# A change to a kernel

A Trainium2 kernel in raw Bass. Each change is traced through the code before it is run; then its result is given, and at the end why.

## The inputs

From the reference program:

~~~python
D_MODEL = 1024
BATCH = 1
SEQ = 512
DEPTH = 1
GDN_HEADS = 8
GDN_DK = 128
GDN_DV = 128
SSD_HEADS = 16
SSD_HEADDIM = 64
SSD_GROUPS = 2
SSD_STATE = 128
CONV_K = 4
CHUNK = 64
D_FF = 2816
FFN_CONV_K = 3
EPS = 1e-6
GDN_QK = GDN_HEADS * GDN_DK
GDN_V = GDN_HEADS * GDN_DV
SSD_D = SSD_HEADS * SSD_HEADDIM
SSD_BC = SSD_GROUPS * SSD_STATE
SSD_HPG = SSD_HEADS // SSD_GROUPS
MIX_WIDTH = GDN_V + SSD_D
GDN_CONV_CH = 2 * GDN_QK + GDN_V
SSD_CONV_CH = SSD_D + 2 * SSD_BC
IN_SPLITS = (GDN_QK, GDN_QK, GDN_V, GDN_V, GDN_HEADS, GDN_HEADS,
             SSD_D, SSD_D, SSD_BC, SSD_BC, SSD_HEADS)
D_IN_PROJ = sum(IN_SPLITS)
DEPTH_2 = 2
Q_BLOCK = 128
NORM_EPS = 1e-6
SB_HEADS = 8
SB_HEAD_DIM = 64
SB_WIDTH = SB_HEADS * SB_HEAD_DIM
POOL_WINDOWS = (2, 4, 8, 16)
POOL_GROUPS = len(POOL_WINDOWS)
POOL_WIDTH = D_MODEL - SB_WIDTH
POOL_GROUP_DIM = POOL_WIDTH // POOL_GROUPS
EVEN_IN_WIDTH = 3 * SB_WIDTH + POOL_WIDTH
EVEN_MIX_WIDTH = SB_WIDTH + POOL_WIDTH
GLA_HEADS = 4
def setup_inputs(seed=0):
    out = dict(first_inputs(seed))
    for name, value in second_inputs(seed + 1).items():
        if name != "x":
            out[name + "_2"] = value
    return out
def setup_inputs(seed=0):
    import zlib
    import numpy as np
    out = dict(_drawn_inputs(seed))
    spreads = {}
    factors = {'ffn_conv_b': 2.775,
     'mix_norm_even_2': 5.283,
     'sb_q_gain_2': 8.0,
     'sb_k_gain_2': 8.0,
     'mix_norm_odd_2': 4.386,
     'gla_b_a_2': 26.933,
     'gla_o_gain_2': 23.639,
     'ffn_norm_2': 4.37,
     'ffn_conv_b_2': 8.0}
    for name, (base, spread) in spreads.items():
        noise = np.random.default_rng([zlib.crc32(name.encode()), seed]).standard_normal(out[name].shape)
        drawn = base * np.exp(spread * noise) if base else spread * noise
        out[name] = __import__('jax').numpy.asarray(drawn.astype(out[name].dtype))
    for name, factor in factors.items():
        out[name] = (out[name] * factor).astype(out[name].dtype)
    return out
~~~

## The kernel

This version passes the check below. Parts that the changes do not touch are left out, as marked.

~~~python
from contextlib import ExitStack
import numpy as np
import concourse.bass as bass
from concourse import mybir
F32 = mybir.dt.float32
F32R = mybir.dt.float32r
ALU = mybir.AluOpType
ACT = mybir.ActivationFunctionType
P = 128
S = 512
D = 1024
KD = D // P
# ... lines 13 to 20 left out
def at(base, i, per):
    return base if i is None else base + per * i
# ... lines 23 to 28 left out
def columns():
    c = Columns()
    for name, n in (("eps", 1), ("g_pre_mix", 8), ("g_post_mix", 8), ("g_pre_ffn", 8), ("g_post_ffn", 8),
# ... lines 32 to 34 left out
                    ("rows", 48), ("pool_count", 64)):
        c.add(name, n)
    return c
def program(nc, x_in, w8, w11, par_in, cst_in, small_in, out, plan):
    cols = columns()
    ctx = ExitStack()
    with ctx:
# ... lines 42 to 125 left out
        def split_hi(act, u, i, per, kt, first=None, behind=SPLIT):
            hi = whi[u % SPLIT] if first is None else first[0]
            act.wait_ge(raw_in[u % RAW], at(16 * (u // RAW + 1), i, 16 * per // RAW))
            if u >= SPLIT and first is None:
                act.wait_ge(unit_done, at(u - behind + 1, i, per))
            nc.scalar.activation(hi[:, 0:kt * P], raw[u % RAW][:, 0:kt * P], ACT.Copy).then_inc(w_hi_ready, 1)
        def split_lo(dve, u, i, per, kt, first=None, behind=SPLIT):
            hi, lo = (whi[u % SPLIT], wlo[u % SPLIT]) if first is None else first
# ... lines 134 to 151 left out
        def fan(pe, c, hi, lo, ready, after=None):
            u0, n = c["u"], c["fan"]
            w = [c["first"][j] if j < 2 else (whi[(u0 + j) % SPLIT], wlo[(u0 + j) % SPLIT]) for j in range(n)]
# ... lines 155 to 166 left out
        def multiply(pe, u, t, i, per, per_t, kt, hi, lo, start=True, stop=True, ready=None, part=None, c=None):
# ... lines 168 to 220 left out
        def later_act(act, c, gain, made):
# ... lines 222 to 225 left out
            next_splits(split_hi, act, c["next"])
# ... lines 227 to 247 left out
        def tail_act(act, c, gain, made):
            ahead_act(act, c, gain, made, KD - 1)
            last_splits(split_hi, act, c["next"]["u"] + 1, 3, KD, c["next"]["first"])
            next_splits(split_hi, act, c["next"])
# ... lines 252 to 285 left out
        def post_dve(dve, c, y, gain, later, later_gain):
# ... lines 287 to 298 left out
            next_splits(split_lo, dve, later["next"])
# ... lines 300 to 306 left out
        def up_act(act, c):
            u0, t0, p0 = c["u"], c["t"], c["pair"]
            def body(g, i):
                def n(base, per):
                    return at(base + per * g, i, per)
# ... lines 312 to 333 left out
        def up_dve(dve, c):
            u0, t0 = c["u"], c["t"]
            def body(g, i):
                def n(base, per):
                    return at(base + per * g, i, per)
# ... lines 339 to 354 left out
        def up_pool(pool, c):
            t0, p0 = c["t"], c["pair"]
            def body(g, i):
                def n(base, per):
                    return at(base + per * g, i, per)
# ... lines 360 to 386 left out
        def back_pe(pe, c, kt, units, hi, lo, ready, square=False, first=None):
            u0, t0 = c["u"], c["t"]
            per = 4 // units
            def body(g, i):
                for j in range(4):
# ... lines 392 to 397 left out
                    if first and g == 0 and j == 0:
                        first()
# ... lines 400 to 468 left out
        def gla_act(act, c):
            u0, t0 = c["u"], c["t"]
            def read(j, out, func=ACT.Copy, scale=1.0, rows=P):
# ... lines 472 to 475 left out
                nc.scalar.activation(out, accum(c, j)[0:rows, :], func, scale=scale).then_inc(acc_read, 1)
# ... lines 477 to 490 left out
            read(0, gla_low[0:16, :], rows=16)
# ... lines 492 to 703 left out
        def span(kb):
            return slice(kb * P, S)
# ... lines 706 to 883 left out
        def sb_pe(pe, c):
# ... lines 885 to 899 left out
            def scores(h):
                i, r = h // 2, slice(HD * (h % 2), HD * (h % 2) + HD)
# ... lines 902 to 931 left out
            def values(i):
# ... lines 933 to 935 left out
                for kb in range(4):
                    for j in range(2):
                        h, r = 2 * i + j, slice(HD * j, HD * j + HD)
# ... lines 939 to 977 left out
        NC, NH = S // P, 8
# ... lines 979 to 1003 left out
        def head_of(table, cols_, base, h):
            v = table[:, base:base + NC * cols_].rearrange("p (c n) -> p c n", c=NC)
# ... lines 1006 to 1013 left out
        def tables_act(act):
            nc.scalar.activation(t_neg[:, :], col("rows", 24, 24), ACT.Exp).then_inc(a_steps, 1)
# ... lines 1016 to 1032 left out
        def tables_dve(dve):
# ... lines 1034 to 1036 left out
            nc.vector.tensor_tensor(arg[:, :, 8:32], ps[:, :, 8:32],
                                    col("rows", 0, 24).unsqueeze(1).to_broadcast([P, NC, 24]), ALU.add).then_inc(a_dve, 1)
# ... lines 1039 to 1064 left out
            return place(name, n * S, FREE + k * TILE)
        c_tap, c_step, c_silu = sem("l_tap_ready"), sem("l_conv_step"), sem("l_silu_ready")
        def tap_act(act, c, cv):
            nc.scalar.activation(cv.out, acc[(c["t"] + cv.unit) % 2][:, :], ACT.Identity, scale=par[:, cv.col + 3:cv.col + 4],
                                 bias=par[:, cv.col + 4:cv.col + 5]).then_inc(c_tap, 1)
        def tap_dve(dve, c, cv, b):
            a, o = acc[(c["t"] + cv.unit) % 2], cv.out
            if b == 1:
                dve.wait_ge(c_tap, cv.m + 1)
            else:
                dve.wait_ge(c_step, 2 * cv.m + b - 1)
            nc.vector.scalar_tensor_tensor(out=o[:, b:S], in0=a[:, 0:S - b], scalar=par[:, cv.col + 3 - b:cv.col + 4 - b],
                                           in1=o[:, b:S], op0=ALU.mult, op1=ALU.add
                                           ).then_inc(acc_read if b == 3 else c_step, 1)
        class Conv:
            def __init__(self, out, unit, col0, m):
                self.out, self.unit, self.col, self.m = out, unit, col0, m
        AM, QK, QD, KN = (at_tile("l_" + n, 8 + 8 * k, 8) for k, n in enumerate(("am", "qk", "qd", "kn")))
        conv_q, conv_k = [at_tile(f"l_q{j}", 40 + j) for j in range(2)], [at_tile(f"l_k{j}", 42 + j) for j in range(2)]
        l_sq, l_rs = [at_tile(f"l_sq{j}", 44 + j) for j in range(2)], [at_tile(f"l_rs{j}", 46 + j) for j in range(2)]
        l_qn, l_gb, l_e, l_eu, l_eg = (at_tile("l_" + n, 3 + k) for k, n in enumerate(("qn", "gb", "e", "eu", "eg")))
        l_blk, l_tmp, l_inv = at_tile("l_blk", 0, 2), at_tile("l_tmp", 2), small
        conv_v, l_z = at_tile("l_v", 40), [at_tile(f"l_z{j}", 42 + 2 * j) for j in range(2)]
        l_xt = [at_tile(f"l_xt{j}", k) for j, k in enumerate((45, 41, 43))]
        l_x, l_m, l_yt, l_small, l_t, l_vb, l_kd = (at_tile("l_" + n, k) for n, k in (
            ("x", 46), ("m", 47), ("yt", 5), ("small", 6), ("t", 7), ("vb", 3), ("kd", 4)))
        l_ors = place("l_ors", S, tab0 + (664 * 4 + LINE - 1) // LINE * LINE)
        l_r, l_state = l_small[:, 0:P], l_small[:, 3 * P:4 * P]
        l_vn = [l_small[:, P:2 * P], l_small[:, 2 * P:3 * P]]
        PLANE = P * P + P
        a_dram = nc.dram_tensor("a_dram", [NH, NC * PLANE], F32, kind="Internal")
        x_dram, xt_dram = (nc.dram_tensor(n, [NH, NC * PLANE], F32, kind="Internal") for n in ("x_dram", "xt_dram"))
        def dram_head(t, h):
# ... lines 1098 to 1104 stand in the diff
            return Conv(conv_k[h % 2][:, :], 2 + 2 * h, cols.start["conv"] + 15 * h + 5, 2 * h + 1)
        def v_conv(h):
            return Conv(conv_v[:, :], 17 + 2 * h, cols.start["conv"] + 15 * h + 10, 2 * NH + h)
        def s_conv(j):
            return Conv(tile(conv_out, j), 33 + j, cols.start["ssd_conv"] + 5 * j, 3 * NH + j)
        s_step, s_sq, s_rs, s_e, s_egb = (sem("l_" + n) for n in (
            "prep_act_step", "qk_squared", "qk_rs", "decay_ready", "egb_ready"))
        p_sum, p_prod = sem("l_qk_summed"), sem("l_products_done")
        GCB, KK, SCORES = 1, 2, 3
        c_n, c_a, c_qk = (sem("l_" + n) for n in ("qk_normed", "a_ready", "scores_ready"))
        g_gb, g_eu, g_qd = (sem("l_" + n) for n in ("gb_ready", "decay_masked", "qd_ready"))
        a_stored, blk_in, z_filled, x_spread, x_in_ = (sem("l_" + n) for n in (
            "a_stored", "blocks_in", "zeros_stored", "inverses_stored", "x_in"))
        xt_in = [sem(f"l_xt_in{j}") for j in range(3)]
        g_zero, c_inv = sem("l_zero_ready"), sem("l_inverse_step")
        s_v, s_yt, s_vn, s_sqo, s_oln, s_ors = (sem("l_" + n) for n in (
            "v_silu", "yt_copied", "vn_copied", "o_squared", "o_ln", "o_rs"))
        p_vt, p_kt, p_yt, p_xyt, p_xy, p_p1, p_vn, p_s, p_o, p_osum = (sem("l_" + n) for n in (
            "v_turned", "k_turned", "yt_done", "xyt_done", "xy_done", "p1_done", "vn_done", "s_done", "o_done", "o_summed"))
        c_vb, c_kd, c_xt, c_x, c_r, c_st, c_t = (sem("l_" + n) for n in (
            "vb_ready", "kd_ready", "xt_updated", "x_updated", "r_ready", "state_ready", "t_ready"))
        g_m, g_o = sem("l_mask_ready"), sem("l_o_ready")
        def prep_act(act, c):
            u0, t0 = c["u"], c["t"]
            def rms(p, i):
                k = 1 - i
                act.wait_ge(p_sum, 2 * p + k + 1)
                if p:
                    act.wait_ge(c_n, 2 * p - 1 + i)
                nc.scalar.activation(l_rs[k][:, :], bank[k][:, :], ACT.Ln, bias=col("eps")).then_inc(s_step, 1)
                act.wait_ge(s_step, 8 * p + i + 3)
                nc.scalar.activation(l_rs[k][:, :], l_rs[k][:, :], ACT.Exp, scale=-0.5).then_inc(s_rs, 1)
            act.wait_ge(unit_done, u0 + 2)
# ... lines 1138 to 1158 left out
                act.wait_ge(unit_done, u0 + 2 * h + 2)
                if h >= 2:
                    act.wait_ge(c_n, 2 * h - 2)
                tap_act(act, c, q_conv(h) if h < NH else v_conv(0))
                split_hi(act, u0 + 3 + 2 * h, None, 0, KD)
                log_exp(act)
                rms(p, 0)
                rms(p, 1)
                act.wait_ge(p_prod, 3 * p + GCB)
                if p:
                    act.wait_ge(c_a, p)
                    act.wait_ge(g_eu, p)
                else:
                    act.wait_ge(a_steps, 8)
                for k in range(NC):
                    nc.scalar.activation(chunk(l_e, k), chunk(bank[2], k), ACT.Abs,
                                         bias=head_col(t_negsum, 8 * k, p)).then_inc(s_step, 1)
                act.wait_ge(s_step, 8 * p + 8)
                nc.scalar.activation(l_e[:, :], l_e[:, :], ACT.Exp, scale=-1.0).then_inc(s_e, 1)
                if p:
                    act.wait_ge(g_qd, p)
                nc.scalar.activation(l_eg[:, :], bank[2][:, :], ACT.Exp).then_inc(s_egb, 1)
        def decayed_dve(dve, p):
            dve.wait_ge(p_prod, 3 * p + KK)
            dve.wait_ge(s_e, p + 1)
            if p == 0:
                dve.wait_ge(a_steps, 8)
            for k in range(NC):
                last = nc.vector.scalar_tensor_tensor(out=chunk(tile(AM, p), k), in0=chunk(bank[3], k),
                                                      scalar=head_col(t_beta, 8 * k, p), in1=chunk(l_e, k),
                                                      op0=ALU.mult, op1=ALU.mult)
            last.then_inc(c_a, 1)
            dve.wait_ge(p_prod, 3 * p + SCORES)
# ... lines 1192 to 1203 stand in the diff
                if j:
                    dve.wait_ge(c_inv, base + 2 * j)
                nc.vector.tensor_tensor(t, a[:, j + 1:32, j:j + 1].to_broadcast([n, m, j + 1]),
                                        x[:, j:j + 1, 0:j + 1].to_broadcast([n, m, j + 1]), ALU.mult).then_inc(c_inv, 1)
                dve.wait_ge(c_inv, base + 2 * j + 1)
                nc.vector.tensor_tensor(x[:, j + 1:32, 0:j + 1], x[:, j + 1:32, 0:j + 1], t, ALU.subtract).then_inc(c_inv, 1)
# ... lines 1210 to 1216 stand in the diff
            tables_dve(dve)
            for b in (1, 2, 3):
                tap_dve(dve, c, q_conv(0), b)
            split_lo(dve, u0 + 3, None, 0, KD)
            softplus_dve(dve)
            for h in range(1, NH + 1):
                p = h - 1
                for b in (1, 2, 3):
                    tap_dve(dve, c, k_conv(p), b)
                split_lo(dve, u0 + 2 + 2 * h, None, 0, KD)
                if p == 0:
                    beta_exp_dve(dve)
# ... lines 1229 to 1235 stand in the diff
                dve.wait_ge(s_rs, 2 * p + 1)
                nc.vector.tensor_tensor(tile(KN, p), conv_k[p % 2][:, :], l_rs[1][:, :], ALU.mult).then_inc(c_n, 1)
                dve.wait_ge(s_rs, 2 * p + 2)
                if p:
                    dve.wait_ge(p_prod, 3 * (p - 1) + SCORES)
                    dve.wait_ge(g_qd, p)
# ... lines 1242 to 1248 stand in the diff
            nc.gpsimd.tensor_tensor(by_chunk(l_gb), head_of(t_ld, 24, 0, h), each_chunk(ones), ALU.mult).then_inc(g_gb, 1)
        def prep_pool(pool, c):
            nc.gpsimd.memset(l_inv[:, :], 0.0).then_inc(g_zero, 1)
            pool.wait_ge(a_dve, 4)
            decays_pool(pool, 0)
            for p in range(NH):
                pool.wait_ge(s_e, p + 1)
                if p:
                    pool.wait_ge(c_qk, p)
                nc.gpsimd.tensor_tensor(by_chunk(l_eu), by_chunk(l_e), each_chunk(upper), ALU.mult).then_inc(g_eu, 1)
                if p < NH - 1:
                    decays_pool(pool, p + 1)
                pool.wait_ge(s_egb, p + 1)
                pool.wait_ge(c_n, 2 * p + 2)
                nc.gpsimd.tensor_tensor(tile(QD, p), l_qn[:, :], l_eg[:, :], ALU.mult).then_inc(g_qd, 1)
                if p == 2:
                    pool.wait_ge(g_zero, 1)
                    pool.wait_ge(z_filled, 32 * NH)
                    nc.gpsimd.memset(l_inv[:, 0:1024:33], 1.0).then_inc(g_zero, 1)
        def four(out, lhs, rhs):
            for k in range(NC):
                last = nc.tensor.matmul(chunk(out, k), chunk(lhs, k), rhs if rhs is upper else chunk(rhs, k), start=True, stop=True)
            return last
        def products(pe, p):
            pe.wait_ge(c_n, 2 * p + 1)
            if p:
                pe.wait_ge(c_qk, p)
            four(bank[3], tile(KN, p), tile(KN, p)).then_inc(p_prod, 1)
            pe.wait_ge(c_n, 2 * p + 2)
            four(bank[4], tile(KN, p), l_qn).then_inc(p_prod, 1)
        def prep_pe(pe, c):
            def unit(n, part=None):
                multiply(pe, c["u"] + n, c["t"] + n, None, 0, 0, KD, HH, HL, part=part)
# ... lines 1282 to 1333 left out
        def heads_act(act, c):
# ... lines 1335 to 1345 left out
            for h in range(NH):
# ... lines 1347 to 1350 left out
                else:
                    act.wait_ge(x_spread, 32 * NH)
# ... lines 1353 to 1356 left out
                    o_rms_act(act, h - 1)
                if h < NH - 1:
                    yt_act(act, h + 1, 5)
                vn(h, 1)
                if h < NH - 1:
                    v_act(act, c, h + 1)
                vn(h, 2)
                if h < NH - 1:
                    z_act(act, c, h + 1)
                else:
                    act.wait_ge(unit_done, u0 + 35)
                    tap_act(act, c, s_conv(1))
                split_hi(act, u0 + 22 + 2 * h, None, 0, KD)
                if h < NH - 1:
                    yt_act(act, h + 1, 6)
                vn(h, 3)
                if h < NH - 1:
                    log_exp(act)
                act.wait_ge(p_o, h + 1)
                if h:
                    act.wait_ge(g_o, h)
                else:
                    act.wait_ge(g_qd, NH)
                nc.scalar.activation(l_t[:, :], bank[1 + h % 2][:, :], ACT.Square).then_inc(s_sqo, 1)
            act.wait_ge(unit_done, u0 + 36)
            tap_act(act, c, s_conv(2))
            split_hi(act, u0 + 37, None, 0, KD)
            log_exp(act)
            o_rms_act(act, NH - 1)
            for j in range(2):
                s_act(act, c, j)
            act.wait_ge(unit_done, u0 + 37)
            tap_act(act, c, s_conv(3))
# ... lines 1390 to 1396 stand in the diff
                dve.wait_ge(p_kt, h + 1)
                nc.vector.tensor_tensor(by_chunk(l_kd), by_chunk(bank[4]), head_of(t_exp, 24, 192, h), ALU.mult).then_inc(c_kd, 1)
            def vb(h):
                dve.wait_ge(p_vt, h + 1)
                if h == 0:
                    dve.wait_ge(g_qd, NH)
                else:
                    dve.wait_ge(c_r, 3 * h)
                nc.vector.tensor_tensor(by_chunk(l_vb), by_chunk(bank[3]), head_of(t_beta, 8, 0, h), ALU.mult).then_inc(c_vb, 1)
            def update(x, y, l, odd):
                x = half_blocks(x[:, :], l, odd)
                return nc.vector.tensor_tensor(x, x, y[:, 0:S // 2].rearrange("p (m b) -> p m b", b=1 << l), ALU.subtract)
            def xt(h, l):
                dve.wait_ge(p_xyt, 2 * h + l - 4)
                if l == 6:
                    dve.wait_ge(c_xt, 2 * h + 1)
                update(l_xt[h % 3], bank[5], l, 1).then_inc(c_xt, 1)
            def x(h):
                dve.wait_ge(p_xy, h + 1)
                update(l_x, bank[3], 5, 0).then_inc(c_x, 1)
            def state(h, k):
                dve.wait_ge(p_s, 3 * h + k + 1)
                if k == 0:
                    nc.vector.tensor_copy(l_state, bank[0][:, 2 * P:3 * P]).then_inc(c_st, 1)
                else:
                    dve.wait_ge(c_st, 3 * h + k)
                    nc.vector.scalar_tensor_tensor(out=l_state, in0=l_state, scalar=head_col(t_exp, 96 + 24 * k, h),
                                                   in1=bank[0][:, 2 * P:3 * P], op0=ALU.mult, op1=ALU.add).then_inc(c_st, 1)
            def rest(h, k):
                dve.wait_ge(p_p1, 3 * h + k)
                nc.vector.scalar_tensor_tensor(out=l_r, in0=bank[0][:, 0:P], scalar=head_col(t_nbe, 8 * k, h),
                                               in1=chunk(l_vb, k), op0=ALU.mult, op1=ALU.add).then_inc(c_r, 1)
            def normed(h):
                dve.wait_ge(s_ors, h + 1)
                nc.vector.scalar_tensor_tensor(out=l_t[:, :], in0=bank[1 + h % 2][:, :], scalar=col("gdn_norm"), in1=l_ors[:, :],
                                               op0=ALU.mult, op1=ALU.mult).then_inc(c_t, 1)
            decayed_dve(dve, NH - 1)
            dve.wait_ge(a_dve, 5)
# ... lines 1435 to 1444 stand in the diff
                state(h, 0)
                tap_dve(dve, c, cv, 1)
                if h:
                    normed(h - 1)
                rest(h, 1)
                tap_dve(dve, c, cv, 2)
                split_lo(dve, u0 + 21 + 2 * h, None, 0, KD)
                state(h, 1)
                tap_dve(dve, c, cv, 3)
                if more:
                    xt(h + 1, 5)
                rest(h, 2)
# ... lines 1457 to 1463 stand in the diff
                    vb(h + 1)
                else:
# ... lines 1466 to 1478 stand in the diff
            normed(NH - 1)
            for b in (1, 2, 3):
                tap_dve(dve, c, s_conv(3), b)
            split_lo(dve, u0 + 38, None, 0, KD)
        def heads_pool(pool, c):
            def mask(h, l):
                n = 2 * h + l - 5
                if n:
                    pool.wait_ge(p_yt, n)
                else:
                    pool.wait_ge(c_n, 2 * NH)
                pool.wait_ge(c_a, h + 1)
                nc.gpsimd.tensor_tensor(by_chunk(l_m), by_chunk(tile(AM, h)), each_chunk(level[l]), ALU.mult).then_inc(g_m, 1)
            def out(h):
                pool.wait_ge(c_t, h + 1)
# ... lines 1494 to 1503 stand in the diff
                if h < NH - 1:
                    mask(h + 1, 6)
                if h:
                    out(h - 1)
                if h < NH - 2:
                    mask(h + 2, 5)
            out(NH - 1)
        def heads_pe(pe, c):
            def unit(n, part):
                multiply(pe, c["u"] + n, c["t"] + n, None, 0, 0, KD, HH, HL, part=part)
            def blocks(out, lhs, rhs, l, odd):
                for k in range(NC):
                    last = nc.tensor.matmul(out[:, 64 * k:64 * k + 64].rearrange("p (m b) -> p m b", b=1 << l),
                                            chunk(lhs, k), half_blocks(chunk(rhs, k), l, odd), start=True, stop=True)
                return last
            def turn_k(h):
                if h:
                    pe.wait_ge(s_yt, 2 * h + 2)
                else:
                    pe.wait_ge(c_qk, NH)
                turn(pe, bank[4], tile(KN, h)).then_inc(p_kt, 1)
            def turn_v(h):
                pe.wait_ge(s_v, h + 1)
                if h:
                    pe.wait_ge(c_x, h + 1)
                else:
                    pe.wait_ge(c_a, NH)
                turn(pe, bank[3], conv_v).then_inc(p_vt, 1)
            def level_yt(h, l):
                pe.wait_ge(g_m, 2 * h + l - 4)
                if l == 5:
                    pe.wait_ge(xt_in[h % 3], 16 * (h // 3 + 1))
# ... lines 1536 to 1593 left out
                unit(a, 0)
                outputs(h, 0)
                if more:
                    level_yt(h + 1, 5)
                old_values(h, 1)
                unit(a, 1)
                new_values(h, 1)
                unit(a, 2)
                outputs(h, 1)
                if more:
                    level_xy(h + 1, 5)
                old_values(h, 2)
                unit(a, 3)
                new_values(h, 2)
                unit(b, 0)
                outputs(h, 2)
                if more:
                    level_yt(h + 1, 6)
                    turn_v(h + 1)
                old_values(h, 3)
                unit(b, 1)
                new_values(h, 3)
                unit(b, 2)
                outputs(h, 3)
                if more:
                    level_xy(h + 1, 6)
                    turn_k(h + 1)
                unit(b, 3)
                pe.wait_ge(s_sqo, h + 1)
                if more:
                    pe.wait_ge(c_vb, h + 2)
                nc.tensor.matmul(bank[3][:, :], ones, l_t[:, :], start=True, stop=True).then_inc(p_osum, 1)
            multiply(pe, c["u"] + 36, c["t"] + 36, None, 0, 0, KD, HH, HL)
# ... lines 1627 to 1646 stand in the diff
                elif h:
                    sp.wait_ge(c_n, 2 * NH)
                else:
                    sp.wait_ge(p_sum, 2 * NH)
                sp.dma_start(l_xt[h % 3][:, :].rearrange("p (c n) -> p c n", c=NC), dram_head(xt_dram, h)).then_inc(xt_in[h % 3], 16)
            def load_x(h):
                if h:
                    sp.wait_ge(p_xyt, 2 * h)
                else:
                    sp.wait_ge(c_n, 2 * NH)
                sp.dma_start(l_x[:, :].rearrange("p (c n) -> p c n", c=NC), dram_head(x_dram, h)).then_inc(x_in_, 16)
            for n, k in enumerate(place_of):
                u = c["u"] + n
                if u >= RAW:
                    sp.wait_ge(w_lo_ready, u - RAW + 1)
                sp.dma_start(raw[u % RAW][:, 0:KD * P], w8[c["w8"] + k:c["w8"] + k + 1, :, :].rearrange(
                    "a p c -> p (a c)")).then_inc(raw_in[u % RAW], 16)
                if n == 6:
                    sp.wait_ge(g_zero, 1)
# ... lines 1666 to 1672 stand in the diff
                    load_xt(0)
# ... lines 1674 to 1690 stand in the diff
        sd_x = [[tile(conv_out, 2), tile(conv_out, 3), tile(x_rest, 0), tile(x_rest, 1)],
                [tile(x_second, k) for k in range(4)]]
        sd_z, sd_btok, sd_xdt, sd_cbm, sd_xdd, sd_ytok, sd_t, sd_st = (at_tile("sd_" + n, k, m) for n, k, m in (
            ("z", 12, 4), ("btok", 16, 1), ("xdt", 17, 4), ("cbm", 25, 1), ("xdd", 26, 1), ("ytok", 27, 1), ("t", 28, 1),
            ("st", 29, 1)))
        sd_u, sd_e, sd_sq = ([at_tile(f"sd_{n}{j}", k + j) for j in range(2)] for n, k in (("u", 21), ("e", 23), ("sq", 30)))
        sd_sq += [at_tile(f"sd_sq{j}", 15 + j) for j in (2, 3)]
        d_u, d_xdd, d_scaled = sem("ssd_u_ready"), sem("ssd_xdd_ready"), sem("ssd_state_scaled")
        d_bt, d_cb, d_d, d_xt, d_yo, d_yd, d_s, d_yt, d_sum = (sem("ssd_" + n) for n in (
            "b_turned", "cb_done", "decay_done", "x_turned", "yoff_done", "ydiag_done", "state_done", "y_turned", "sum_done"))
        d_e, d_sq, d_ln, d_rs, d_zs = (sem("ssd_" + n) for n in ("exp_ready", "sq_ready", "ln_ready", "rs_ready", "z_silu"))
        d_btok, d_cbm, d_xdt, d_g, d_t, d_ytok, d_st, d_yf, d_yg, d_o = (sem("ssd_" + n) for n in (
            "btok_ready", "cbm_ready", "xdt_ready", "g_ready", "t_ready", "ytok_ready", "state_ready", "yf_ready",
            "gated", "o_ready"))
        def of_heads(table, col0, heads_, width):
            return table[:, col0:col0 + heads_].unsqueeze(2).to_broadcast([P, heads_, width])
        def by_head(t, heads_=8):
            return t[:, :].rearrange("p (h n) -> p h n", h=heads_)
        REST = [(sd_x[0][2], 4), (sd_x[0][3], 5)] + [(tile(sd_z, k), None) for k in range(4)] + [
            (sd_b[1], 6), (sd_c[1], 7)] + [(sd_x[1][k], 8 + k) for k in range(4)] + [
            (tile(sd_z, k), None) for k in range(4)]
        def unit_counts(c, k):
            return c["u"] + 37 + k, c["t"] + 37 + k, 24 + (REST[k][1] or 0)
        def rest_act(act, c, k):
            u, t, m = unit_counts(c, k)
            act.wait_ge(unit_done, u + 1)
            split_hi(act, u + 2, None, 0, KD)
            if REST[k][1]:
                w = cols.start["ssd_conv"] + 5 * REST[k][1]
                nc.scalar.activation(REST[k][0][:, :], acc[t % 2][:, :], ACT.Identity, scale=par[:, w + 3:w + 4],
                                     bias=par[:, w + 4:w + 5]).then_inc(c_tap, 1)
        def rest_dve(dve, c, k):
            u, t, m = unit_counts(c, k)
            o, a = REST[k][0], acc[t % 2]
# ... lines 1725 to 1741 left out
        def rest_pe(pe, c, k, part=None):
            u, t, _ = unit_counts(c, k)
            multiply(pe, u, t, None, 0, 0, KD, HH, HL, part=part)
        def ssd_act(act, c):
# ... lines 1746 to 1751 left out
            def chunks(g, first):
                log_exp(act)
                decays(4 * g)
                for k in range(NC):
                    if k < NC - 1:
                        decays(4 * g + k + 1)
                    rest_act(act, c, first + k)
# ... lines 1759 to 1762 left out
                for k in range(NC):
                    rest_silu(act, c, first + k, d_zs)
# ... lines 1765 to 1803 left out
        def ssd_dve(dve, c):
# ... lines 1805 to 1819 left out
            def chunks(g, first):
                masked(g, 0)
                steps(g, 0)
                for k in range(NC):
# ... lines 1824 to 1848 left out
                    rest_dve(dve, c, first + k)
# ... lines 1850 to 1918 left out
                            nc.gpsimd.tensor_tensor(by_head(sd_st), by_head(sd_st),
                                                    of_heads(t_exp, 96 + 24 * k + 8 + 8 * g, 8, 64), ALU.mult).then_inc(d_scaled, 1)
                    elif g == 0:
                        u_of(1, 0)
        def ssd_sums(pe, g):
            for k in range(4):
                pe.wait_ge(d_sq, 4 * g + k + 1)
                nc.tensor.matmul(bank[3][:, :], ones, sd_sq[k][:, :], start=k == 0, stop=k == 3).then_inc(d_sum, 1)
        def ssd_pe(pe, c):
            def decays(g, k):
                n = 4 * g + k
                for q in range(2):
                    pe.wait_ge(d_u, 2 * n + q + 1)
                    if n:
                        pe.wait_ge(d_e, 2 * (n - 1) + q + 1)
                    for j in range(4):
                        last = nc.tensor.matmul(chunk(bank[q], j), chunk(sd_u[q], j), upper, start=True, stop=True)
                    last.then_inc(d_d, 1)
            def start(g):
                pe.wait_ge(c_silu, 2 + 6 * g)
                if g:
                    pe.wait_ge(d_ytok, 4 * g)
                    pe.wait_ge(d_yf, 4 * g)
                turn(pe, bank[4], sd_b[g]).then_inc(d_bt, 1)
                for k in range(NC):
                    last = nc.tensor.matmul(chunk(bank[5], k), chunk(sd_b[g], k), chunk(sd_c[g], k), start=True, stop=True)
                last.then_inc(d_cb, 1)
                decays(g, 0)
            def chunks(g, first):
                for k in range(NC):
                    n = 4 * g + k
                    if k:
                        pe.wait_ge(d_st, 3 * g + k)
# ... lines 1952 to 1957 stand in the diff
                    for j in range(4):
                        last = nc.tensor.transpose(chunk(bank[2], j), chunk(sd_x[g][j], k), ident)
                    last.then_inc(d_xt, 1)
# ... lines 1961 to 1967 stand in the diff
                        nc.tensor.matmul(bank[3][:, :], chunk(sd_c[g], k), sd_st[:, :], start=True, stop=True).then_inc(d_yo, 1)
                    pe.wait_ge(d_xdt, n + 1)
                    pe.wait_ge(d_g, 2 * n + 2)
                    pe.wait_ge(d_btok, g + 1)
                    if n:
                        pe.wait_ge(d_ytok, n)
                    for j in range(8):
                        last = nc.tensor.matmul(bank[4][:, 64 * j:64 * j + 64], chunk(sd_e[j // 4], j % 4),
                                                tile(sd_xdt, k)[:, 64 * j:64 * j + 64], start=True, stop=True)
                    last.then_inc(d_yd, 1)
                    if k < NC - 1:
# ... lines 1979 to 1985 stand in the diff
                        last = nc.tensor.transpose(chunk(bank[5], j), chunk(sd_ytok, j), ident)
                    last.then_inc(d_yt, 1)
            rest_pe(pe, c, 0)
            rest_pe(pe, c, 1)
            start(0)
            chunks(0, 2)
            rest_pe(pe, c, 6)
            rest_pe(pe, c, 7)
            ssd_sums(pe, 0)
            for k in range(8, 11):
                rest_pe(pe, c, k)
            start(1)
            rest_pe(pe, c, 11)
            chunks(1, 12)
        MIX = [(m, 0) for m in range(4)] + [(m, 1) for m in range(4)] + [(m, h) for m in range(4, KD) for h in range(2)]
        total1 = place("total1", S, FREE + 22 * TILE)
        def mix_acc(c, k):
            return bank[k - 1] if k in (2, 3) else acc[(c["t"] + k) % 2]
        def mix_act(act, c):
            log_exp(act)
            for m, (k, h) in enumerate(MIX):
                u = c["u"] + m
                act.wait_ge(unit_done, u + 1)
                if h:
                    square(act, c, mix_acc(c, k)[:, :], k, sq1, total1)
                if m in (0, 1):
                    pass
                elif m < len(MIX) - 2:
                    split_hi(act, u + 2, None, 0, KD)
                else:
                    last_splits(split_hi, act, u + 2, m - len(MIX) + 4, KD, c["next_first"])
        def mix_dve(dve, c):
# ... lines 2018 to 2080 left out
        for at_, (kind, arg) in enumerate(plan):
            c = dict(n)
            if kind in SPARE:
                at0 = 8 * FIRST[plan[at_ - 2]]
                c["fan"] = 3 if plan[at_ - 1][0] == "post" else 2
                c["spare"], c["first"] = [bank[b] for b in SPARE[kind]], first_weights[at0]
                stages[-2][2]["next_first"] = first_weights[at0]
                n["norm"]["next"] = c
# ... lines 2089 to 2194 left out
        def _(dve):
            dve.wait_ge(params_in, 32)
            split_lo(dve, 0, None, 0, KD)
            for kind, arg, c, more in stages:
# ... lines 2199 to 2201 left out
                elif kind == "later":
                    later_low(dve, c, arg, KD - 1)
                    last_splits(split_lo, dve, c["next"]["u"] + 1, 3, KD, c["next"]["first"])
                    next_splits(split_lo, dve, c["next"])
# ... lines 2206 to 2286 left out
def kernel(**a):
# ... lines 2288 to 2313 left out
    put("rows", np.tile(np.concatenate([a[n] for n in ("gdn_dt_bias", "ssd_dt_bias", "gdn_a_log", "ssd_a_log")]), (P, 1)))
# ... lines 2315 to 2321 left out
    first = [np.concatenate([b_a, a_a, dt_s, np.zeros((D, P - 32), np.float32)], axis=1)]
    first += [tile_of(w, h) for h in range(8) for w in (q, k, v, z)]
    for g in range(2):
        first += [tile_of(b_s, g), tile_of(c_s, g)] + [tile_of(w, 4 * g + j) for w in (x_s, z_s) for j in range(4)]
# ... lines 2326 to 2330 left out
    w8 = [np.concatenate(first, axis=1), a["w_out"], pairs(a["w_up"]), np.concatenate(even, axis=1), even_out,
# ... lines 2332 to 2344 left out
~~~

## The check

Each version is built for the chip and then run in the instruction-level simulator with its race detector on. The run must end, and the outputs must be finite and agree with the reference within bounds. A version can fail by a data race, a semaphore race, a deadlock, NaN or inf, wrong values, a read of memory that it has not written, or a refusal by the build. The simulator fills memory that was never written with NaN and refuses most reads of bytes that still belong to an earlier tile.

## Change 1, to the kernel above

~~~diff
--- before.py
+++ after.py
@@ -1098,7 +1098,12 @@
             return bass.AP(t, h * NC * PLANE, [[P, P], [PLANE, NC], [1, P]])
         def dram_blocks(t, h):
             return bass.AP(t, h * NC * PLANE, [[PLANE // 4, 16], [P, 32], [1, 32]])
-        FIRST_BATCH = 4
+        BATCHES = ((0, 1, 2), (3, 4, 5), (6, 7))
+        BATCH_AT = (0, 64, 0)
+        def batch_rows(batch):
+            return slice(BATCH_AT[batch], BATCH_AT[batch] + 16 * len(BATCHES[batch]))
+        def heads_until(batch):
+            return BATCHES[batch][-1] + 1
         def q_conv(h):
             return Conv(conv_q[h % 2][:, :], 1 + 2 * h, cols.start["conv"] + 15 * h, 2 * h)
         def k_conv(h):
@@ -1192,12 +1197,12 @@
             dve.wait_ge(g_eu, p + 1)
             nc.vector.tensor_tensor(tile(QK, p), bank[4][:, :], l_eu[:, :], ALU.mult).then_inc(c_qk, 1)
         def inverse_dve(dve, batch, j0, j1):
-            n, rows, base = 16 * FIRST_BATCH, slice(0, 16 * FIRST_BATCH), 63 * batch
+            n, rows, base = 16 * len(BATCHES[batch]), batch_rows(batch), 63 * batch
             a = l_blk[rows, :].rearrange("p (i j) -> p i j", j=32)
             x = l_inv[rows, :].rearrange("p (i j) -> p i j", j=32)
             if j0 == 0:
-                dve.wait_ge(blk_in, 16 * FIRST_BATCH * (batch + 1))
-                dve.wait_ge(g_zero, 2 + 2 * batch)
+                dve.wait_ge(blk_in, 16 * heads_until(batch))
+                dve.wait_ge(g_zero, 4 if batch == 2 else 2)
             for j in range(j0, j1):
                 m = 31 - j
                 t = l_tmp[rows, 0:m * (j + 1)].rearrange("p (i c) -> p i c", c=j + 1)
@@ -1210,7 +1215,8 @@
             if j1 == 31:
                 dve.wait_ge(c_inv, base + 62)
                 nc.vector.tensor_copy(a, x.rearrange("p i j -> p j i")).then_inc(c_inv, 1)
-        INVERSE_A = {(5, 1): (0, 4), (6, 0): (4, 8), (6, 1): (8, 12), (7, 0): (12, 15), (7, 1): (15, 19), (8, 0): (19, 31)}
+        INVERSE_A = {(4, 1): (0, 0, 4), (5, 0): (0, 4, 8), (5, 1): (0, 8, 11), (6, 0): (0, 11, 14), (6, 1): (0, 14, 17),
+                     (7, 0): (0, 17, 20), (7, 1): (0, 20, 25), (8, 0): (0, 25, 31), (8, 1): (1, 0, 5)}
         def prep_dve(dve, c):
             u0 = c["u"]
             split_lo(dve, u0 + 2, None, 0, KD)
@@ -1229,7 +1235,7 @@
                 else:
                     decayed_dve(dve, p - 1)
                 if (h, 0) in INVERSE_A:
-                    inverse_dve(dve, 0, *INVERSE_A[h, 0])
+                    inverse_dve(dve, *INVERSE_A[h, 0])
                 for b in (1, 2, 3):
                     tap_dve(dve, c, q_conv(h) if h < NH else v_conv(0), b)
                 split_lo(dve, u0 + 3 + 2 * h, None, 0, KD)
@@ -1242,7 +1248,7 @@
                 nc.vector.scalar_tensor_tensor(out=l_qn[:, :], in0=conv_q[p % 2][:, :], scalar=P ** -0.5, in1=l_rs[0][:, :],
                                                op0=ALU.mult, op1=ALU.mult).then_inc(c_n, 1)
                 if (h, 1) in INVERSE_A:
-                    inverse_dve(dve, 0, *INVERSE_A[h, 1])
+                    inverse_dve(dve, *INVERSE_A[h, 1])
         def decays_pool(pool, h):
             if h:
                 pool.wait_ge(p_prod, 3 * (h - 1) + GCB)
@@ -1390,7 +1396,9 @@
             split_hi(act, u0 + 38, None, 0, KD)
             for j in (2, 3):
                 s_act(act, c, j)
-        INVERSE_B = {0: ((3, 7), (7, 11), (11, 15)), 1: ((15, 18), (18, 22), (22, 26)), 2: ((26, 31),)}
+        INVERSE_B = {0: ((1, 12, 15), (1, 15, 19), (1, 19, 23)), 1: ((1, 23, 27), (1, 27, 31), (2, 0, 5)),
+                     2: ((2, 5, 8), (2, 8, 12), (2, 12, 15)), 3: ((2, 15, 18), (2, 18, 22), (2, 22, 25)),
+                     4: ((2, 25, 31), None, None)}
         def heads_dve(dve, c):
             u0 = c["u"]
             def kd(h):
@@ -1435,10 +1443,11 @@
             split_lo(dve, u0 + 20, None, 0, KD)
             kd(0)
             vb(0)
+            inverse_dve(dve, 1, 5, 9)
             xt(0, 5)
             x(0)
             xt(0, 6)
-            inverse_dve(dve, 1, 0, 3)
+            inverse_dve(dve, 1, 9, 12)
             for h in range(NH):
                 more = h < NH - 1
                 cv = v_conv(h + 1) if more else s_conv(0)
@@ -1457,7 +1466,7 @@
                 if more:
                     x(h + 1)
                 if h in INVERSE_B:
-                    inverse_dve(dve, 1, *INVERSE_B[h][0])
+                    inverse_dve(dve, *INVERSE_B[h][0])
                 state(h, 2)
                 rest(h, 3)
                 if more:
@@ -1466,13 +1475,13 @@
                     for b in (1, 2, 3):
                         tap_dve(dve, c, s_conv(1), b)
                 split_lo(dve, u0 + 22 + 2 * h, None, 0, KD)
-                if h < 2:
-                    inverse_dve(dve, 1, *INVERSE_B[h][1])
+                if h < 4:
+                    inverse_dve(dve, *INVERSE_B[h][1])
                 if more:
                     xt(h + 1, 6)
                     kd(h + 1)
-                if h < 2:
-                    inverse_dve(dve, 1, *INVERSE_B[h][2])
+                if h < 4:
+                    inverse_dve(dve, *INVERSE_B[h][2])
             for b in (1, 2, 3):
                 tap_dve(dve, c, s_conv(2), b)
             split_lo(dve, u0 + 37, None, 0, KD)
@@ -1494,10 +1503,10 @@
                 pool.wait_ge(acc_read, c["t"] + 18 + 2 * h + 1)
                 nc.gpsimd.tensor_tensor(tile(O, h), l_t[:, :], l_z[h % 2][:, :], ALU.mult).then_inc(g_o, 1)
             mask(0, 5)
-            pool.wait_ge(x_spread, 32 * FIRST_BATCH)
-            nc.gpsimd.memset(l_inv[:, :], 0.0).then_inc(g_zero, 1)
+            pool.wait_ge(x_spread, 32 * heads_until(0))
+            nc.gpsimd.memset(l_inv[batch_rows(2), :], 0.0).then_inc(g_zero, 1)
             pool.wait_ge(g_zero, 3)
-            nc.gpsimd.memset(l_inv[:, 0:1024:33], 1.0).then_inc(g_zero, 1)
+            nc.gpsimd.memset(l_inv[batch_rows(2), 0:1024:33], 1.0).then_inc(g_zero, 1)
             mask(0, 6)
             mask(1, 5)
             for h in range(NH):
@@ -1627,20 +1636,22 @@
         def load_l1(sp, c):
             place_of = [0] + [4 * h + j for h in range(NH) for j in (1, 2)] + [3, 4, 7] + [
                 4 * h + j for k in range(NH - 2) for h, j in ((k + 1, 4), (k + 2, 3))] + [4 * (NH - 1) + 4] + list(range(33, 53))
+            def block_rows(h):
+                batch = next(b for b in range(3) if h in BATCHES[b])
+                first = BATCH_AT[batch] + 16 * BATCHES[batch].index(h)
+                return slice(first, first + 16)
             def store_a(h):
                 sp.wait_ge(c_a, h + 1)
                 sp.dma_start(dram_head(a_dram, h), tile(AM, h).rearrange("p (c n) -> p c n", c=NC)).then_inc(a_stored, 16)
                 sp.wait_ge(a_stored, 16 * (h + 1))
-                j = h % FIRST_BATCH
-                sp.dma_start(l_blk[16 * j:16 * j + 16, :], dram_blocks(a_dram, h)).then_inc(blk_in, 16)
+                sp.dma_start(l_blk[block_rows(h), :], dram_blocks(a_dram, h)).then_inc(blk_in, 16)
             def spread(batch):
                 sp.wait_ge(c_inv, 63 * (batch + 1))
                 sp.wait_ge(z_filled, 32 * NH)
-                for j in range(FIRST_BATCH):
-                    h, rows = FIRST_BATCH * batch + j, slice(16 * j, 16 * j + 16)
-                    sp.dma_start(dram_blocks(xt_dram, h), l_blk[rows, :]).then_inc(x_spread, 16)
-                    sp.dma_start(dram_blocks(x_dram, h), l_inv[rows, :]).then_inc(x_spread, 16)
-                sp.wait_ge(x_spread, 32 * FIRST_BATCH * (batch + 1))
+                for h in BATCHES[batch]:
+                    sp.dma_start(dram_blocks(xt_dram, h), l_blk[block_rows(h), :]).then_inc(x_spread, 16)
+                    sp.dma_start(dram_blocks(x_dram, h), l_inv[block_rows(h), :]).then_inc(x_spread, 16)
+                sp.wait_ge(x_spread, 32 * heads_until(batch))
             def load_xt(h):
                 if h >= 3:
                     sp.wait_ge(p_vn, 4 * (h - 3) + 4)
@@ -1666,7 +1677,7 @@
                     for t in (x_dram, xt_dram):
                         for h in range(NH):
                             sp.dma_start(dram_head(t, h), l_inv[:, 0:S].rearrange("p (c n) -> p c n", c=NC)).then_inc(z_filled, 16)
-                if n in (10, 12, 14, 16):
+                if n in range(10, 21, 2):
                     store_a((n - 10) // 2)
                 if n == 22:
                     spread(0)
@@ -1674,17 +1685,19 @@
                     load_x(0)
                     load_xt(1)
                     load_xt(2)
-                    for h in range(FIRST_BATCH, NH - 1):
-                        store_a(h)
+                    store_a(NH - 2)
                 if n == 24:
                     store_a(NH - 1)
                 if n in range(24, 37, 2):
                     h = (n - 24) // 2
-                    load_x(h + 1)
                     if h == 2:
                         spread(1)
-                        load_xt(4)
-                    if h + 3 < NH and h != 1:
+                        load_xt(3)
+                    if h == 5:
+                        spread(2)
+                        load_xt(6)
+                    load_x(h + 1)
+                    if 0 < h < NH - 3 and h + 3 not in (3, 6):
                         load_xt(h + 3)
         x_rest, b_c, x_second = at_tile("sd_x_rest", 4, 2), at_tile("sd_b_c", 6, 2), at_tile("sd_x_second", 8, 4)
         sd_b, sd_c = [tile(conv_out, 0), tile(b_c, 0)], [tile(conv_out, 1), tile(b_c, 1)]
@@ -1952,6 +1965,8 @@
                     else:
                         rest_pe(pe, c, first, 0)
                         rest_pe(pe, c, first, 1)
+                        if g:
+                            rest_pe(pe, c, first, 2)
                         pe.wait_ge(c_silu, 6 + 6 * g)
                         if g:
                             pe.wait_ge(d_xdt, 4)
@@ -1961,7 +1976,10 @@
                     if k:
                         rest_pe(pe, c, first + k, 0)
                         rest_pe(pe, c, first + k, 1)
-                    rest_pe(pe, c, first + k, 2)
+                    if k or g == 0:
+                        rest_pe(pe, c, first + k, 2)
+                    if k == 0:
+                        rest_pe(pe, c, first, 3)
                     if k:
                         if n > 1:
                             pe.wait_ge(d_t, 3 * g + k - 1)
@@ -1979,7 +1997,8 @@
                         pe.wait_ge(d_xdd, 3 * g + k + 1)
                         nc.tensor.matmul(bank[2][:, :], chunk(sd_btok, k), sd_xdd[:, :], start=True, stop=True).then_inc(d_s, 1)
                         decays(g, k + 1)
-                    rest_pe(pe, c, first + k, 3)
+                    if k:
+                        rest_pe(pe, c, first + k, 3)
                     pe.wait_ge(d_ytok, n + 1)
                     pe.wait_ge(d_yf, n) if n else pe.wait_ge(d_cbm, 1)
                     for j in range(4):
~~~

### Trace

1. The diff, hunk by hunk.
- `BATCHES` splits the eight heads 3/3/2. `BATCH_AT` puts them on `l_blk`/`l_inv` rows 0:48, 64:112 and 0:32.
- `inverse_dve` takes new rows, `base = 63 * batch`, `blk_in` thresholds 48/96/128 and `g_zero` thresholds 2/2/4.
- `INVERSE_A`, `INVERSE_B`, and the calls in `prep_dve` and `heads_dve` get a new schedule.
- `heads_pool` waits `x_spread` 96 and memsets only `l_inv[0:32]`.
- `load_l1` changes `block_rows`, stores six heads early, and uses three spreads and new `load_xt`/`load_x` places.
- `ssd_pe` moves parts of `rest_pe`.

2. Segment coverage.
- Batch 0 runs 0-4-8-11-14-17-20-25-31.
- Batch 1 runs 0-5 at (8,1), then 5-9, 9-12, 12-15, 15-19, 19-23, 23-27, 27-31.
- Batch 2 runs 0-5 (h=1), 5-8-12-15 (h=2), 15-18-22-25 (h=3), 25-31 (h=4).
- Each batch makes 62 increments plus one copy, 63 in all, so bases 0, 63 and 126 fit. At h=4 only index 0 is called, since `if h < 4` guards the `None` entries. Coverage closes.

3. Operands. Every operand of a batch starts on one partition, 0 or 64, with 48 or 32 rows, so two VectorE SBUF inputs never start in different quadrants. `l_tmp` uses the same rows. Legal.

4. Is `l_inv` ready for each batch? The first pool memsets cover all partitions and the diagonal, giving `g_zero` 2. Batch 1 uses rows 64:112, which nobody rewrites. Batch 2 waits `g_zero` 4. The pool's memset of rows 0:32 follows `pool.wait_ge(x_spread, 32 * heads_until(0))`, which is 96. `spread(1)` can raise `x_spread` further, but the end of `spread(0)` makes SP wait for 96 first, so only the first six DMAs can meet that wait. Closed.

5. Is `l_blk` safe to reload? `store_a(6)` writes rows 0:16 after `spread(0)` has waited `x_spread` 96, and `store_a(7)` writes rows 16:32 later still. Rows 64:112 are separate from batch 0. Closed.

6. `blk_in` for batch 0: can `wait_ge(blk_in, 48)` be met by head 3's DMA? The wait stands at (4,1). `store_a(3)` first does `sp.wait_ge(c_a, 4)`. The fourth `c_a` comes from `decayed_dve(dve, p - 1)` with p=4, at h=5, later on VectorE than the wait. So head 3's increments cannot exist yet, and 48 means heads 0, 1 and 2 only.

7. `blk_in` for batch 1: the wait for 96 stands at (8,1). `store_a(6)` waits `c_a` 7, and that increment comes from `decayed_dve(dve, 6)` at h=8, before (8,1). What else stands before `store_a(6)` at n=22?
- `spread(0)` needs `c_inv` 63, which segment (8,0) produces, also before (8,1).
- It also needs `z_filled`, and `x_spread` 96 from its own DMAs.
- `load_xt(0)` waits `p_sum` 16.
- `load_x(0)` and `load_xt(1)` wait `c_n` 16, incremented by the `l_qn` write just before (8,1).
- `a_stored` 112 is about stores into `a_dram`.

None of these comes after the VectorE wait, and none shows that head 5's `blk_in` DMA has completed. `store_a(5)` issues that DMA at n=20 and never waits for it.

8. Can other increments then meet the 96? Head 6's load adds 16 to the same `blk_in`. With heads 3 and 4 landed (80), part of head 5's sixteen plus part of head 6's sixteen can reach 96. The Trainium skill's DMA page says that completion is not FIFO per issuing engine, and that two in-flight DMAs sharing one semaphore let such a wait pass before the earlier has landed. Both are on the SP queue, which gives issue order only. The old code waited for 64 with only four DMAs possible, and for 128 as the grand total. The new wait at 96 has an unordered later increment. This is a semaphore race, with stale rows 96:112 of `l_blk` possible behind it.

9. Batch 2's 128 is the grand total of `blk_in`, so no later increment exists. Fine.

10. `load_xt` places, run by hand from n=24.
- h=0: no `load_xt`.
- h=1 (n=26): `0 < 1 < 5` and 4 is not in (3, 6), so `load_xt(4)`.
- h=2 (n=28): `spread(1)`, `load_xt(3)`, `load_x(3)`, `load_xt(5)`.
- h=3: 6 is excluded.
- h=4 (n=32): `load_xt(7)`.
- h=5 (n=34): `spread(2)`, `load_xt(6)`.

Head 4 belongs to batch 1 and is spread only at n=28, so its `xt_dram` is read at n=26 holding only the zero fill. Head 7 is likewise read at n=32 before `spread(2)`. The old `h != 1` had excluded the first.

11. Is that read ordered before the later write? `spread(1)` waits `c_inv` 126, `z_filled`, and `w_lo_ready` through the raw loads. `xt_in[1]` for head 4 is waited in `level_yt(4, 5)`, at PE h=3. None of the three depends on that. So the DMA read and the spread write of head 4's DRAM blocks are also unordered: a data race. The value loaded from an early read is finite and wrong, since its inverse blocks are zeros.

12. Deadlock? `load_xt(4)` waits `p_vn` 8, the end of head 1. Its weights run to about unit 24, already loaded by n=26. `load_x(2)` is issued before it. `spread(1)` needs VectorE at h=1, index 1. `spread(2)` needs h=4. No cycle shows in printed lines.

13. `ssd_pe`: at k=0 with g=1, parts 0, 1, 2 then 3 are issued. At k=0 with g=0, part 3 is issued earlier, right after part 2. At k>0 the order is 0, 1, 2, 3. Each part appears once. The inside of `multiply` is left out.

14. Weighing. Two faults stand. The wait at `blk_in` 96 is met first, at the end of `prep_dve`, and no printed wait orders head 6's increment against it. The early `load_xt(4)` and `load_xt(7)` come later, as an unordered DRAM read and write with wrong data behind them. The version should fail, most likely reported first as a semaphore race on `blk_in`, with a data race on `xt_dram` the next candidate.

Verdict before the run: it fails with a semaphore race (chance of passing: 4 in 100).

### Result

The version failed with a data race.

~~~text
RaceCondition: Single-core race (core 0)
WRITE(xt_dram) without proper synchronization with prior op READ(xt_dram) that updates l_xt_in1 to 32, but this WRITE only waited on l_xt_in1 >= 16. Both are SDMA packets (numbered per (queue, engine) ring, over the whole run, in the order their producers registered them): prior is packets on HWDGE queue of SP (qSPDynamicHW) engines 0,1,2,3,4,5,6,7,8,9,10,11,12,13,14,15 (#77 on engine 0); current is packets on HWDGE queue of SP (qSPDynamicHW) engines 0,1,2,3,4,5,6,7,8,9,10,11,12,13,14,15 (#82 on engine 0): the two DMAs spray these bytes over their engines differently (or the simulator does not [cut]
Prior Instruction I-331 :  SP DMACopy wait:S[l_vn_done]>=8 out=[dt.float32@l_xt1_171_set:[[512, 128], [128, 4], [1, 128]]] in=[dt.float32@xt_dram_set+264192:[[128, 128], [16512, 4], [1, 128]]] queue=qSPDynamicHW mode=Copy oob_is_err=True cce_op=AluOpType.bypass single_packet=False ant_dge_precooked=True  update:S[l_xt_in1]+=16
Current Instruction I-340 :  SP DMACopy out=[dt.float32@xt_dram_set+264192:[[4128, 16], [128, 32], [1, 32]]] in=[dt.float32@l_blk_165_set+81920:[[1024, 16], [32, 32], [1, 32]]] queue=qSPDynamicHW mode=Copy oob_is_err=True cce_op=AluOpType.bypass single_packet=False ant_dge_precooked=True  update:S[l_inverses_stored]+=16
~~~

## Trying a fix

Steps 10 and 11 found this: offset 264192 is 4 * NC * PLANE, head 4; I-331 is `load_xt(4)` with `S[l_vn_done]>=8`, I-340 the spread's write. Heads 4 and 7 must load after their spreads. The shared `blk_in` of steps 7 and 8 gets its missing wait too.

~~~diff
--- before.py
+++ after.py
@@ -1686,4 +1686,5 @@
                     load_xt(1)
                     load_xt(2)
+                    sp.wait_ge(blk_in, 16 * heads_until(1))
                     store_a(NH - 2)
                 if n == 24:
@@ -1698,6 +1699,6 @@
                         load_xt(6)
                     load_x(h + 1)
-                    if 0 < h < NH - 3 and h + 3 not in (3, 6):
-                        load_xt(h + 3)
+                    for later_head in {2: (4, 5), 5: (7,)}.get(h, ()):
+                        load_xt(later_head)
         x_rest, b_c, x_second = at_tile("sd_x_rest", 4, 2), at_tile("sd_b_c", 6, 2), at_tile("sd_x_second", 8, 4)
         sd_b, sd_c = [tile(conv_out, 0), tile(b_c, 0)], [tile(conv_out, 1), tile(b_c, 1)]
~~~

Every `load_xt` now follows the `x_spread` wait of its batch. Heads 4 and 7 load at n=28 and n=34, before PE heads 3 and 6 need them, and their `p_vn` waits (8 and 20) concern earlier heads, so no cycle appears. The `blk_in` wait for 96 counts six issued loads. The remaining risks are the raw-buffer depth and the left-out inside of `multiply`, where a fault may have been hidden. Chance of passing: 82 in 100.

The patched version passed the check.

The run confirms that the moved loads close the reported race; the patched version was not run on a chip. It cures the fault and gives up only the earlier placing of `load_xt(4)` and `load_xt(7)`. The first try's "missing wait" is false: `blk_in` was already ordered by the full `a_stored` and `x_spread` waits, so the added line is redundant, and no run tested it alone. No further place to mend shows.

## Why change 1 failed

The deciding rule is that two DMAs on the same bytes, one of them writing, need a wait between them that shows the earlier one complete when they divide the bytes over the engines differently; the Trainium skill's DMA page gives the case of a DMA that reads what an earlier DMA wrote: wait for the writer's completion semaphore before issuing it. Each spread ends in that wait, `sp.wait_ge(x_spread, 32 * heads_until(batch))`. The early `load_xt(4)` stood before its spread, so the message reports the pair from the other side: the spread's write was issued with no wait for that load's `xt_in[1]` at 32, and the two DMAs divide the bytes over the engines differently.

Before the change `h != 1` kept head 4 out of its early trip, and `load_xt(4)` stood after `spread(1)`, which wrote heads 4 to 7 together; head 7 therefore came later too. A chip would be harmed, since each early load precedes its data.

The trace in hindsight. Steps 10 and 11 found the true fault. Step 8 went wrong, and step 14 ranked it first. Step 14 is false where it counts two faults and says that no printed wait orders head 6's increment, since only the early loads are a fault. Step 8 took `dve.wait_ge(blk_in, 16 * heads_until(batch))`, 96 for batch 1, as open to head 6's increments.

It skipped `sp.wait_ge(a_stored, 16 * (h + 1))` inside `store_a(6)`, which step 7 had dismissed as being about `a_dram`. Head 6's store follows head 5's block load on the SP queue. Slowest dims of 128 and 16 put both on all 16 engines. The Trainium skill's DMA page says that each engine's semaphore increment is a strongly ordered write, landing after every earlier write from that engine. So `a_stored` at 112 means that head 5's sixteen `blk_in` increments have landed before head 6's block load is issued. The page's shared-semaphore warning concerns two DMAs in flight together, which does not hold here.

So step 7's sentence that none of those waits shows head 5's `blk_in` DMA complete is false. The `x_spread` wait for 96 at the end of `spread(0)` shows it as well, since those DMAs also have slowest dims of 16 and follow head 5's block load. The failing run bears this out: it reached the writes of `spread(1)`, which come after VectorE has passed the wait for 96, and reported nothing on `blk_in`.

To carry over. When a batch split moves the point at which DRAM blocks are written, list for every head the trip that spreads it and the trip that loads it. Before calling a shared DMA count a race, check whether the uncounted increment is ordered after the wait, or after the increments that the wait counts. A full completion wait on a DMA that comes later on the same queue than every DMA the wait counts, with all of them on all 16 engines and adding 16 each, placed before the uncounted DMA is issued, proves the second.
